# A change to a kernel

A Trainium2 kernel in raw Bass. Each change is traced through the code before it is run; then its result is given, and at the end why.

## The inputs

From the reference program:

~~~python
D_MODEL = 1024
BATCH = 1
SEQ = 256
DEPTH = 2
D_MIX = D_MODEL
RET_HEADS = 4
RET_HEAD_DIM = 128
RET_WIDTH = RET_HEADS * RET_HEAD_DIM
RET_CHUNK = 128
GDN_HEADS = 4
GDN_HEAD_DIM = 128
GDN_WIDTH = GDN_HEADS * GDN_HEAD_DIM
GDN_CHUNK = 64
CONV_K = 5
D_FF = 2816
MEM_LEN = 256
XATTN_HEADS = 4
XATTN_HEAD_DIM = D_MODEL // XATTN_HEADS
ROPE_BASE = 10000.0
NORM_EPS = 1e-6
N_SUBLAYERS = 4
IN_COLS = 4 * RET_WIDTH + 4 * GDN_WIDTH + 4 * GDN_HEADS
IN_SPLITS = (RET_WIDTH, 2 * RET_WIDTH, 3 * RET_WIDTH, 4 * RET_WIDTH,
             4 * RET_WIDTH + 3 * GDN_WIDTH, 4 * RET_WIDTH + 4 * GDN_WIDTH,
             4 * RET_WIDTH + 4 * GDN_WIDTH + 2 * GDN_HEADS)
DEPTH_2 = 1
CHUNK = 64
D_MIX_2 = D_MODEL
N_GROUPS = 4
GW = D_MIX_2 // N_GROUPS
HEAD_DIM = 64
N_HEADS_GROUP = GW // HEAD_DIM
ATTN_LEFT_CHUNKS = 8
N_BAND = ATTN_LEFT_CHUNKS + 1
REL_CLIP = 256
ATTN_SCALE = HEAD_DIM ** -0.5
NEG_INF = -1e30
RWKV_W_RANK = 32
RWKV_A_RANK = 32
RWKV_G_RANK = 64
LRU_CONV = 4
def setup_inputs(seed=0):
    out = dict(first_inputs(seed))
    for name, value in second_inputs(seed + 1).items():
        if name != "x":
            out[name + "_2"] = value
    return out
def setup_inputs(seed=0):
    import zlib
    import numpy as np
    out = dict(_drawn_inputs(seed))
    spreads = {}
    factors = {'gdn_norm': 3.545,
     'norm_mix_post_2': 2.952,
     'norm_mlp_pre_2': 2.791,
     'norm_mlp_post_2': 3.252,
     'attn_rel_bias_2': 5.705,
     'hgrn_norm_2': 5.191,
     'rwkv_w2_2': 4.658,
     'rwkv_a0_2': 5.795,
     'rwkv_ln_w_2': 5.56,
     'rwkv_ln_b_2': 25.096,
     'lru_conv_b_2': 28.24,
     'lru_wa_2': 139.944,
     'lru_ba_2': 200.0,
     'lru_bx_2': 200.0,
     'lru_wx_2': 34.208,
     'lru_lambda_2': 25.224,
     'lru_conv_w_2': 8.0}
    for name, (base, spread) in spreads.items():
        noise = np.random.default_rng([zlib.crc32(name.encode()), seed]).standard_normal(out[name].shape)
        drawn = base * np.exp(spread * noise) if base else spread * noise
        out[name] = __import__('jax').numpy.asarray(drawn.astype(out[name].dtype))
    for name, factor in factors.items():
        out[name] = (out[name] * factor).astype(out[name].dtype)
    return out
~~~

## The kernel

This version passes the check below. Parts that the changes do not touch are left out, as marked.

~~~python
from contextlib import ExitStack
import numpy as np
import concourse.bass as bass
from concourse import mybir
F32 = mybir.dt.float32
F32R = mybir.dt.float32r
I32 = mybir.dt.int32
ALU = mybir.AluOpType
ACT = mybir.ActivationFunctionType
AXX = mybir.AxisListType.X
MUL, ADD, SUB, MAX, MIN = ALU.mult, ALU.add, ALU.subtract, ALU.max, ALU.min
P = 128
TOK = 256
NT = TOK // P
D = 1024
KD = D // P
# ... lines 17 to 21 left out
EPS = 1e-6
# ... lines 23 to 25 left out
class Queue:
    def __init__(self, sem):
        self.sem, self.count, self.steps, self.seen = sem, 0, [], {}
    def wait(self, marks):
        for sem, value in marks:
# ... lines 31 to 33 left out
    def do(self, after, *instructions):
        self.wait(after)
        self.steps += [lambda e, f=f: f() for f in instructions[:-1]]
        self.steps.append(lambda e, f=instructions[-1]: f().then_inc(self.sem, 1))
        self.count += 1
        return (self.sem, self.count)
    def last(self):
        return [(self.sem, self.count)] if self.count else []
    def dma(self, after, sem, total, dst, src):
        self.wait(after)
        self.steps.append(lambda e: e.dma_start(dst, src).then_inc(sem, 16))
# ... lines 45 to 48 left out
def shape_constants():
# ... lines 50 to 54 left out
    for name in ("fwd", "bwd"):
        masks = []
        for b in LEVELS:
            m = (i // (2 * b) == j // (2 * b)) & (i % (2 * b) >= b) & (j % (2 * b) < b)
            masks.append(f(m if name == "fwd" else m.T))
# ... lines 60 to 68 left out
    parts["headcol"] = f(i // 64 == np.arange(2)[None, :])
# ... lines 70 to 79 left out
def build(nc, a, out, dbg=None):
    _, const_at = shape_constants()
    with ExitStack() as ctx:
        def sb(name, shape, dt=F32):
            return ctx.enter_context(nc.sbuf_tensor(name, shape, dt))
# ... lines 85 to 87 left out
        V, S, G, T = nc.vector, nc.scalar, nc.gpsimd, nc.tensor
        psum = ctx.enter_context(nc.psum_tensor("psum", [P, 8, 512], F32))
        ring = sb("weight_ring", [P, NSLOT, SLAB])
# ... lines 91 to 93 left out
        x = sb("x", [P, NT, D])
        xnT = sb("xnT", [P, KD, TOK])
        memkT = sb("memkT", [P, KD, TOK])
        memv = sb("memv", [P, NT, D])
        mixT = xnT
        consts = sb("consts", [P, max(e for _, e in const_at.values())])
        gains = sb("gains", [P, 96])
        taps = sb("taps", [P, 120])
        vecs = sb("vecs", [P, 48])
        post_w = sb("post_w", [P, 1, D])
        cosT = sb("cosT", [P, TOK])
        sinT = sb("sinT", [P, TOK])
        ssq = sb("ssq", [P, 4])
        sp_l = sb("softplus_lambda", [P, 2])[:, :]
        lt, lb = sb("lambda_steps", [P, 6]), sb("forget_floor", [P, 8])
        lt, lb = (v[:, :].rearrange("p (a b) -> p a b", b=2) for v in (lt, lb))
        inv_rms = sb("inv_rms", [P, 4])
        softmax_s = sb("softmax_s", [P, 16])
        minus_half = sb("minus_half", [P, 16])
# ... lines 113 to 125 left out
        def carve(*shape):
            n = int(np.prod(shape))
            assert arena_at[0] + n <= ARENA, (arena_at, n)
            v = arena[:, arena_at[0]:arena_at[0] + n]
            arena_at[0] += n
            assert arena_at[0] <= ARENA - keep_tail[0], arena_at
            names = "abcd"[:len(shape)]
            if len(shape) == 1:
                return v
            return v.rearrange(f"p ({' '.join(names)}) -> p {' '.join(names)}",
                               **{names[k]: shape[k] for k in range(1, len(shape))})
        def C(name):
            lo, hi = const_at[name]
            return consts[:, lo:hi]
        ident = C("ident")
# ... lines 141 to 147 left out
        def V_(after, *f):
            return dve.do(after, *f)
        load_sems = {}
        def load(dst, src, after=(), group="setup"):
            if group not in load_sems:
                load_sems[group] = [sem(f"{group}_landed"), 0]
            g = load_sems[group]
            g[1] += 16
            return sp.dma(after, g[0], g[1], dst, src)
        bank_free = [[] for _ in range(8)]
# ... lines 158 to 163 left out
        def slab(src, rows, cols):
# ... lines 165 to 168 left out
            mark = sp.dma(slot_free[s], slot_landed[s], slot_loads[s], view, src)
# ... lines 170 to 174 left out
        def mm(o, l, r, start=True, stop=True):
            return lambda: T.matmul(o, l, r, start=start, stop=stop)
# ... lines 177 to 180 left out
        def project_T(w, c0, srcT, after, banks=(4, 5, 6, 7)):
# ... lines 182 to 188 left out
        def project_N(w, c0, srcT, after, n=256, banks=(4, 5, 6, 7)):
# ... lines 190 to 214 left out
        def split(src, hi, lo, after):
            mh = act.do(after, lambda: S.copy(hi, src))
            return V_([mh], lambda: V.tensor_tensor(lo, src, hi.bitcast(F32), SUB))
        cuts = [0]
        class SplitStream:
# ... lines 220 to 222 left out
            def load(self, n):
                self.loaded = [slab(*source) for source in self.sources[:n]]
# ... lines 225 to 272 left out
        load(x[:, :, :], a["x"][0].rearrange("(t p) d -> p t d", p=P), group="first")
        load(consts[:, 0:P], a["consts"][:, 0:P], group="first")
        flat_rows = lambda v: v.rearrange("a b c -> (a b c)" if len(v.shape) == 3 else "a b -> (a b)").rearrange("(r c) -> r c", c=P)
        r = 0
        for name in ("norm_pre", "mem_norm", "norm_mix_pre_2", "norm_mlp_pre_2"):
            v = flat_rows(a[name])
            first = load(staging[r:r + v.shape[0], :], v, group="first")
            r += v.shape[0]
        half_set = pool.do([], lambda: G.memset(minus_half[:, :], -0.5))
        t0 = pe.do([first], tr(psum[:, 4, 0:96], staging[0:96, :]))
        gains_set = V_([t0], lambda: V.tensor_copy(gains[:, :], psum[:, 4, 0:96]))
        bank_free[4] = [gains_set]
        for q in (pe, act, pool, dve):
            q.wait([first, gains_set, half_set])
# ... lines 287 to 293 stand in the diff
            load(late_staging[0:120, 0, :], a["gdn_conv"].rearrange("l j (r c) -> (l j r) c", c=P))
# ... lines 295 to 301 stand in the diff
                r += v.shape[0]
            vec_at["end"] = r
# ... lines 304 to 311 stand in the diff
            n = vec_at["end"]
            b, free = take()
            t0 = pe.do(free, tr(psum[:, b, 0:120], late_staging[0:120, 0, :]), tr(psum[:, b, 256:256 + n], late_staging[0:n, 1, :]))
            m = V_([t0], lambda: V.tensor_copy(taps[:, :], psum[:, b, 0:120]),
                   lambda: V.tensor_copy(vecs[:, 0:n], psum[:, b, 256:256 + n]))
            bank_free[b] = [m]
            for q in (dve, act):
                q.wait([m])
            yield
            yield from rotary_tables()
            yield from recurrent_constants()
        def vec(name, k=0):
            c = vec_at[name] + k
            return vecs[:, c:c + 1]
        def inverse_root(dst, src, after, scale, eps=EPS, gain=1.0):
# ... lines 327 to 332 stand in the diff
            return root
        def normed_columns(src, scaled, dstT, gain_at, t, root, split_too, banks, held):
            marks = []
            for g in range(2):
                half = slice(512 * g, 512 * g + 512)
                m = act.do([root], lambda half=half: S.mul(scaled[:, t, half], src[:, t, half], inv_rms[:, t:t + 1]))
                b, free = take(banks)
                mt = pe.do([m] + free, *[tr(psum[:, b, P * j:P * j + P],
                                            scaled[:, t, P * (4 * g + j):P * (4 * g + j + 1)]) for j in range(4)])
                c = gain_at + 4 * g
                piece = dstT[:, 4 * g:4 * g + 4, P * t:P * t + P]
                mv = V_([mt] + held, lambda b=b, piece=piece, c=c: V.tensor_tensor(
                    piece, psum[:, b, :].rearrange("p (j n) -> p j n", j=4),
                    gains[:, c:c + 4].unsqueeze(2).to_broadcast([P, 4, P]), MUL))
                bank_free[b] = [mv]
                marks.append((g, piece, mv))
            ready = []
            for g, piece, mv in marks:
                if split_too:
                    hi, lo = (x_hl[:, i, 4 * g:4 * g + 4, P * t:P * t + P] for i in range(2))
                    mh = act.do([mv] + held, lambda hi=hi, piece=piece: S.copy(hi, piece))
# ... lines 354 to 356 left out
        def norm_T(src, dstT, gain_at, scaled, after, split_too=False, banks=(4, 5, 6, 7)):
            roots = [normed_rows(src, scaled, t, after[t]) for t in range(NT)]
            ready = [normed_columns(src, scaled, dstT, gain_at, t, roots[t], split_too, banks, []) for t in range(NT)]
            return [ready[0][0], ready[1][0]], [ready[0][1], ready[1][1]]
        def recurrent_constants():
            lam = vecs[:, vec_at["lru_lambda_2"]:vec_at["lru_lambda_2"] + 2]
            e_, z_, q_ = lt[:, 0], lt[:, 1], lt[:, 2]
            ml = act.do([], lambda: S.activation(e_, lam, ACT.Abs))
            ml = act.do([ml], lambda: S.activation(e_, e_, ACT.Exp, scale=-1.0))
            ml = V_([ml], lambda: V.tensor_scalar(z_, e_, 2.0, None, ADD))
            ml = V_([ml], lambda: V.reciprocal(z_, z_))
# ... lines 368 to 380 left out
            lgt = vecs[:, vec_at["hgrn_lb_logits_2"]:vec_at["hgrn_lb_logits_2"] + 2]
            m = V_([], lambda: V.tensor_tensor(lb[:, 0], lgt, lgt, SUB))
            m = act.do([m], lambda: S.activation(lb[:, 0], lb[:, 0], ACT.Exp))
            m = V_([m], lambda: V.reciprocal(lb[:, 1], lb[:, 0]))
# ... lines 385 to 388 left out
        def rotary_tables():
# ... lines 390 to 393 left out
            m = V_([m], lambda: V.tensor_scalar(ang, ang, C("freq"), None, MUL))
# ... lines 395 to 406 left out
        def load_post(src, k):
            return load(post_w[:, k, :], src.partition_broadcast(P), x_marks[0] + x_marks[1], group="post_gain")
        normed = [None]
        def residual(done, wmark, half, following_norm, held=()):
# ... lines 411 to 415 left out
            def length(t):
                m = act.do([done[t]] + held, lambda: S.activation(sc[t], h[t], ACT.Square, accum_out=ssq[:, t:t + 1]))
                return inverse_root(inv_rms[:, t:t + 1], ssq[:, t:t + 1], [m], 1.0 / D, gain=half)
            def add(t, root):
                ma = V_([root, wmark], lambda: V.scalar_tensor_tensor(sc[t][:, 0], h[t][:, 0], inv_rms[:, t:t + 1], w[:, 0], MUL, MUL))
                mp = pool.do([ma], lambda: G.tensor_tensor(x[:, t, 0:512], x[:, t, 0:512], stage_scratch[:, t, 0:512], ADD))
# ... lines 422 to 437 left out
        def dump(name, tile, marks):
            if dbg and name in dbg:
                load(dbg[name], tile, marks + dve.last() + act.last() + pool.last() + pe.last(), group="dump")
# ... lines 441 to 449 left out
        def ffn(stream, post_src, following_norm, aside=iter(())):
# ... lines 451 to 458 left out
            for i in range(n_groups):
# ... lines 460 to 474 left out
                for j, (b, m) in enumerate(evac):
                    ma = act.do([m] + h32_read[j], lambda b=b, j=j: S.activation(silu[:, j, :], psum[:, b, 0:256], ACT.Silu))
# ... lines 477 to 498 left out
        def inverses(systems, size, per, masks, levels, fill, LM, W, taken, banks):
# ... lines 500 to 504 left out
            eye = ident[0:p, 0:p].unsqueeze(1).to_broadcast([p, per, size])
# ... lines 506 to 508 left out
            for n in range(len(levels)):
                last = n == len(levels) - 1
                for s, st in enumerate(state):
                    mk = C(masks[s])[0:p, P * n:P * n + size].unsqueeze(1).to_broadcast([p, per, size])
                    lmm = pool.do(st["lm"] + lm_read[s], lambda s=s, st=st, mk=mk: G.tensor_tensor(
# ... lines 514 to 525 left out
                    st["w"] = act.do([m] + st["w_read"], lambda s=s, bv=bv: S.copy(W[0:p, s], bv))
# ... lines 527 to 530 left out
                for s, st in enumerate(state):
                    b2, b2v, free2 = bank()
                    m2 = pe.do([st["w"]] + free2 + st["x"], *[mm(b2v[:, h, :], st["X"][:, h, :], W[0:p, s, h, :]) for h in range(per)])
                    st["w_read"] = [m2]
# ... lines 535 to 538 left out
                    st["xt"] = [V_([m2], lambda st=st, b2v=b2v: V.tensor_tensor(st["XT"], st["XT"], b2v, SUB))]
# ... lines 540 to 545 left out
        def softplus(dst, src, scratch, after):
            m = act.do(after, lambda: S.activation(scratch, src, ACT.Abs))
            m = act.do([m], lambda: S.activation(scratch, scratch, ACT.Exp, scale=-1.0))
            m = act.do([m], lambda: S.activation(scratch, scratch, ACT.Ln, bias=1.0))
            return V_([m], lambda: V.scalar_tensor_tensor(dst, src, 0.0, scratch, MAX, ADD))
        WORK8 = tuple(range(8))
        def mixer(l, following):
            stage_start(held)
            w = a["w_in"][l]
            W = 512
            BANKS = (2, 3, 4, 5, 6, 7)
            mix = carve(NT, D)
            ready = normed[0][0] + normed[0][1]
            colN = lambda c0, n=256: project_N(w, c0, xnT, ready, n, banks=BANKS)
            colT = lambda c0: project_T(w, c0, xnT, ready, banks=BANKS)
# ... lines 561 to 567 left out
            m = act.do([m], lambda b=b: S.copy(abT, psum[0:16, b, 0:256]))
# ... lines 569 to 573 left out
            m = V_([m], lambda: V.tensor_tensor(g_a, ab[:, :, 0:8], dtb[:, 8 * l:8 * l + 8].unsqueeze(1).to_broadcast([P, NT, 8]), ADD))
            m = softplus(g, g_a, sp_s, [m])
            gm = V_([m, mea], lambda: V.scalar_tensor_tensor(g, g, -1.0, ea.unsqueeze(1).to_broadcast([P, NT, 8]), MUL, MUL))
            raw = carve(12, TOK + 4)
            qkv = carve(12, TOK)
            zero = pool.do([], lambda: G.memset(raw[:, :, 0:2], 0.0), lambda: G.memset(raw[:, :, TOK + 2:TOK + 4], 0.0))
            silu_done = []
            for i in range(6):
                b, pv, m = colT(4 * W + 256 * i)
                if i == 0:
                    mload = load(memv[:, :, :], a["mem"][0].rearrange("(t p) d -> p t d", p=P), held, group="memory")
                if i == 2:
                    wmark = load_post(a["norm_post"][l, 1], 0)
                m = act.do([m, zero], lambda i=i, pv=pv: S.copy(raw[:, 2 * i:2 * i + 2, 2:TOK + 2], pv))
# ... lines 588 to 591 left out
                for j in range(1, 5):
                    mc = [V_([mc[c - 2 * i]], lambda c=c, j=j, tap=tap: V.scalar_tensor_tensor(
# ... lines 594 to 599 left out
                silu_done.append(act.do([mc], lambda i=i: S.activation(qkv[:, 2 * i:2 * i + 2, :], qkv[:, 2 * i:2 * i + 2, :], ACT.Silu)))
# ... lines 601 to 617 left out
            for i in range(4):
# ... lines 619 to 623 left out
                pv = psum[:, b, :].rearrange("p (a b) -> p a b", a=2)
# ... lines 625 to 660 left out
            L, X, XT = carve(4, 4, P), carve(4, 4, P), carve(4, 4, P)
# ... lines 662 to 667 left out
            for c, (d, t) in enumerate(combos):
# ... lines 669 to 673 left out
                m2 = V_([m1], *[lambda h=h, c=c, bv=bv: V.tensor_scalar(dec[:, 1, h, :], bv[:, h, :], Gn[:, c, h:h + 1], 0.0, SUB, MIN) for h in range(4)])
# ... lines 675 to 712 left out
            def rotary(i):
                src, rot_s = qr[:, 2 * i:2 * i + 2, :], pt_ring[i % 2]
                b, free = take(BANKS)
                pv = psum[:, b, :].rearrange("p (a b) -> p a b", a=2)
                m = pe.do([r_marks[("r", i)]] + free, mm(psum[:, b, :], C("rotate"), src.rearrange("p a b -> p (a b)")))
                ms = V_([m] + ret["pt"][i % 2], lambda: V.tensor_tensor(rot_s, pv, sinT[:, :].unsqueeze(1).to_broadcast([P, 2, TOK]), MUL))
# ... lines 719 to 722 left out
            def retain(h):
# ... lines 724 to 726 left out
                m = V_([m], lambda: V.scalar_tensor_tensor(dh, C("behind"), gb, dh, MUL, ADD))
# ... lines 728 to 741 left out
            def retained(t):
# ... lines 743 to 746 left out
                m = V_(ret["o"] + before, lambda: V.tensor_reduce(mu, bv, AXX, ADD))
                m = V_([m], lambda: V.tensor_scalar(mu, mu, 1.0 / HD, None, MUL))
                mc = V_([m] + ret["decay"][0] + ret["decay"][1], lambda: V.tensor_tensor(o, bv, bc(mu), SUB))
                bank_free[t] = [mc]
                ms = act.do([mc] + ret["pt"][0] + before, lambda: S.activation(sq_r, o, ACT.Square))
                mr = V_([ms], lambda: V.tensor_reduce(var, sq_r, AXX, ADD))
                mr = inverse_root(var, var, [mr], 1.0 / HD)
                m = V_([mr], lambda: V.tensor_tensor(o, o, bc(var), MUL))
                m = pool.do([m, r_marks[("g", 0)], r_marks[("g", 1)]], lambda: G.tensor_tensor(ret_o[:, t], ret_o[:, t], rg[:, t, :], MUL))
                ret["ln"] = [m]
            fills = [] + mem_jobs
            for i in range(4):
                fills.append(lambda i=i: keep(*colT(256 * i), qr[:, 2 * i:2 * i + 2, :], ("r", i)))
            for i in range(2):
                fills.append(lambda i=i: keep(*colN(2 * W + 256 * i), rv[:, :, 256 * i:256 * i + 256], ("v", i)))
                fills += [lambda i=i: rotary(2 * i), lambda i=i: rotary(2 * i + 1)]
            for i in range(2):
                fills.append(lambda i=i: keep(*colN(3 * W + 256 * i), rg[:, :, 256 * i:256 * i + 256], ("g", i), ACT.Silu))
                fills += [lambda i=i: retain(2 * i), lambda i=i: retain(2 * i + 1)]
            for i in range(2):
                fills.append(lambda i=i: keep(*colN(7 * W + 256 * i), z[:, :, 256 * i:256 * i + 256], ("z", i), ACT.Silu))
                fills.append(lambda i=i: retained(i))
            z_ready = []
            def gain_z():
                for t in range(NT):
                    zt = z[:, t, :].rearrange("p (h n) -> p h n", h=4)
                    z_ready.append(pool.do([r_marks[("z", 0)], r_marks[("z", 1)]], lambda zt=zt: G.tensor_tensor(
                        zt, zt, gnw[:, P * l:P * l + P].unsqueeze(1).to_broadcast([P, 4, P]), MUL)))
# ... lines 775 to 781 left out
            xts = inverses([(L[:, c], X[:, c], XT[:, c], [lmarks[c]]) for c in range(4)], P, 4,
                           ["fwd", "fwd", "bwd", "bwd"], LEVELS, fill,
# ... lines 784 to 789 left out
            out_step, out_finish = project_out(a["w_out"][l], mixT)
            retained_T = to_T(ret_o, mixT, ret["ln"], range(4))
# ... lines 792 to 794 left out
            for c, (d, t) in enumerate(combos):
# ... lines 796 to 801 left out
                if t != first[d]:
# ... lines 803 to 805 left out
                    m = act.do([m], lambda c=c, bv2=bv2: S.copy(wT[:, c], bv2))
# ... lines 807 to 811 left out
            for d in range(2):
# ... lines 813 to 817 left out
                m = act.do([m] + list(kbm.values()) + list(ktm.values()), lambda d=d, bv=bv: S.copy(state[:, d], bv))
# ... lines 819 to 828 left out
            for t in range(NT):
# ... lines 830 to 840 left out
                ms = act.do([m] + list(wm.values()), lambda sq=sq, bv=bv: S.activation(sq, bv, ACT.Square))
                mr = V_([ms], lambda sq=sq, t=t: V.tensor_reduce(r4[:, t], sq, AXX, ADD))
                mr = inverse_root(r4[:, t], r4[:, t], [mr], 1.0 / HD)
# ... lines 844 to 849 left out
            mixed = to_T(mix[:, :, W:2 * W], mixT, mix_marks, range(4, 8))
            arena_free = everything()
            done = out_finish(mixed)
# ... lines 853 to 857 left out
        def to_T(src, dstT, after, tiles=range(KD), banks=(4, 5, 6, 7)):
            marks = []
            tiles = list(tiles)
            for t in range(NT):
                for g in range(0, len(tiles), 4):
                    n = min(4, len(tiles) - g)
                    b, free = take(banks)
                    m = pe.do((after[t] if isinstance(after[0], list) else after) + free, *[tr(psum[:, b, P * j:P * j + P], src[:, t, P * (g + j):P * (g + j + 1)]) for j in range(n)])
                    m = V_([m], lambda b=b, g=g, t=t, n=n: V.tensor_copy(
                        dstT[:, tiles[g]:tiles[g] + n, P * t:P * t + P], psum[:, b, 0:P * n].rearrange("p (j n) -> p j n", j=n)))
                    bank_free[b] = [m]
                    marks.append(m)
            return marks
        def cross_sources(l):
            return [columns(a["xattn_q"][l], 256 * i) for i in range(4)] + [rows(a["xattn_o"][l], 2 * i) for i in range(4)]
        def cross(l, stream):
# ... lines 874 to 879 left out
            def query(i):
                b, pv, m = split_project_T(stream, ready)
                m = act.do([m] + ready[0] + ready[1], lambda: S.copy(qT[:, 2 * i:2 * i + 2, :], pv))
# ... lines 883 to 886 left out
            scale = 256 ** -0.5
            def weigh(h):
# ... lines 889 to 891 left out
                pv = psum[:, b, :].rearrange("p (t m) -> p t m", t=2)
                m = V_([m], lambda: V.tensor_reduce(top[:, h], pv, AXX, MAX))
                m = V_([m], lambda: V.tensor_scalar(top[:, h], top[:, h], -scale, None, MUL))
                for t in range(NT):
                    m = act.do([m], lambda t=t: S.activation(prob[:, h, t, :], pv[:, t, :], ACT.Exp, bias=top[:, h, t:t + 1],
                                                             scale=scale, accum_out=total[:, h, t:t + 1]))
                bank_free[b] = [m]
                m = V_([m], lambda: V.reciprocal(total[:, h], total[:, h]))
# ... lines 900 to 907 left out
            def attend(h):
# ... lines 909 to 911 left out
                m = act.do([m], lambda: S.copy(oT[:, 2 * h:2 * h + 2, :], psum[:, b, :].rearrange("p (j t) -> p j t", j=2)))
# ... lines 913 to 957 left out
        plan["ffn1", 0].load(3)
# ... lines 959 to 971 left out
        def mixer2(following):
# ... lines 973 to 978 left out
            A0, H0, R0, U0 = 0, 768, 1792, 2688
            ready = normed[0][0] + normed[0][1]
            colT = lambda c0: project_T(w, c0, xnT, ready, banks=WORK8)
            colN = lambda c0: project_N(w, c0, xnT, ready, banks=WORK8)
            def kept(job, dst, fn=None, after=(), **kw):
                b, pv, m = job
                if fn is None:
                    m = act.do([m] + list(after), lambda: S.copy(dst, pv))
                else:
                    m = act.do([m] + list(after), lambda: S.activation(dst, pv, fn, **kw))
                bank_free[b] = [m]
                return m
            def half_sums(src, after, banks=WORK8):
                b, free = take(banks)
                m = pe.do(list(after) + free, mm(psum[:, b, :], C("half"), src))
                return b, psum[:, b, :].rearrange("p (j t) -> p j t", j=2), m
            qa, ka, va = carve(2, TOK), carve(2, TOK), carve(NT, 256)
            marks = {}
            def attention_in():
                b, pv, m = colT(A0)
                marks["q"] = act.do([m], lambda pv=pv: S.mul(qa, pv, 64 ** -0.5))
                bank_free[b] = [marks["q"]]
# ... lines 1001 to 1007 stand in the diff
                b, pv, m = colT(H0 + 256)
                m1 = act.do([m], lambda pv=pv: S.activation(fb, pv, ACT.Sigmoid))
                m2 = act.do([m1], lambda pv=pv: S.activation(kb, pv, ACT.Sigmoid, scale=-1.0))
                bank_free[b] = [m2]
                marks["hf"] = V_([m2], *[lambda j=j: V.tensor_scalar(fb[:, j, :], fb[:, j, :], lb[:, 3, j:j + 1], lb[:, 2, j:j + 1], MUL, ADD) for j in range(2)],
                                 *[lambda j=j: V.tensor_scalar(kb[:, j, :], kb[:, j, :], lb[:, 3, j:j + 1], None, MUL) for j in range(2)])
# ... lines 1014 to 1020 stand in the diff
            pm = []
            for i in range(3):
                pm.append(kept(colT(R0 + 256 * i), pc[:, 2 * i:2 * i + 2, 1:TOK + 1]))
            s, wv, landed = slab(*columns(w, R0 + 768, P))
            b, free = take(WORK8)
            m = pe.do([landed] + free + ready, *[mm(psum[:, b, 0:256], wv[:, k, :], xnT[:, k, :], k == 0, k == KD - 1) for k in range(KD)])
            slot_free[s] = [m]
            m = act.do([m], lambda b=b: S.copy(pc[:, 6, 1:TOK + 1], psum[:, b, 0:256]))
            bank_free[b] = [m]
# ... lines 1030 to 1034 left out
            for h in range(4):
                load(reach[:, h, :], bass.AP(rb.tensor, h * 513 + 1, [[1, P], [1, 384]]), group="small2")
            lora = C("bwd")[:, 512:768]
            load(lora[0:32, :], a["rwkv_w2_2"][0], group="small2")
            load(lora[32:64, :], a["rwkv_a2_2"][0], group="small2")
            load(lora[64:128, :], a["rwkv_g2_2"][0], group="small2")
            gate_w = carve(2, 2, P)
            zm = pool.do([], lambda: G.memset(gate_w, 0.0))
            for k, name in enumerate(("lru_wa_2", "lru_wx_2")):
                for n in range(4):
                    small2 = load(gate_w[64 * (n % 2):64 * (n % 2) + 64, k, n // 2, 64 * (n % 2):64 * (n % 2) + 64],
# ... lines 1046 to 1048 left out
            xm = V_([m], *[lambda k=k: V.scalar_tensor_tensor(xs[:, k, :], xs[:, k, :], vec("rwkv_mu_2", k), pc[:, k, 1:TOK + 1], MUL, ADD)
# ... lines 1050 to 1053 left out
            kk, k2, t1 = carve(2, TOK), carve(2, TOK), carve(2, TOK)
            flat = lambda v: v.rearrange("p j t -> p (j t)")
            m = V_([xm], *[lambda j=j: V.tensor_scalar(kk[:, j, :], kT0[:, j, :], vec("rwkv_k_k_2", j), None, MUL) for j in range(2)])
            m2 = V_([m], lambda: V.tensor_tensor(t1, kk, kk, MUL))
            b, pv, m2 = half_sums(flat(t1), [m2])
            m2 = act.do([m2], lambda pv=pv: S.activation(t1, pv, ACT.Sqrt))
            bank_free[b] = [m2]
            m2 = V_([m2], lambda: V.tensor_scalar(t1, t1, 1e-12, None, MAX))
            m2 = V_([m2], lambda: V.reciprocal(t1, t1))
            kkm = V_([m2], lambda: V.tensor_tensor(kk, kk, t1, MUL))
            lw, aT, gT = carve(2, TOK), carve(2, TOK), carve(2, TOK)
# ... lines 1065 to 1070 left out
            m = act.do([ml], *[lambda j=j, b=b: S.activation(lw[:, j, :], psum[:, b, 256 * j:256 * j + 256], ACT.Sigmoid, bias=vec("rwkv_w0_2", j)) for j in range(2)])
            bank_free[b] = [m]
            lwm = V_([m], lambda: V.tensor_scalar(lw, lw, -float(np.exp(-0.5)), None, MUL))
            (b, ml) = banks3[1]
            am = act.do([ml], *[lambda j=j, b=b: S.activation(aT[:, j, :], psum[:, b, 256 * j:256 * j + 256], ACT.Sigmoid, bias=vec("rwkv_a0_2", j)) for j in range(2)])
            bank_free[b] = [am]
            (b, ml) = banks3[2]
            gm = act.do([ml], lambda b=b: S.copy(gT, psum[:, b, :].rearrange("p (j t) -> p j t", j=2)))
            bank_free[b] = [gm]
            recurrence_query()
            m = V_([am], *[lambda j=j: V.tensor_scalar(k2[:, j, :], aT[:, j, :], 1.0, vec("rwkv_k_a_2", j), SUB, MUL) for j in range(2)])
# ... lines 1082 to 1084 left out
            cum, ecum, eneg, eprev = carve(2, TOK), carve(2, TOK), carve(2, TOK), carve(2, TOK)
            cm = V_([lwm], *[lambda j=j: V.tensor_tensor_scan(cum[:, j, :], C("resets"), lw[:, j, :], 0.0, MUL, ADD) for j in range(2)])
            m = V_([cm], lambda: V.tensor_tensor(eprev, cum, lw, SUB))
            e1 = act.do([cm], lambda: S.activation(ecum, cum, ACT.Exp))
            e2 = act.do([cm], lambda: S.activation(eneg, cum, ACT.Exp, scale=-1.0))
            e3 = act.do([m], lambda: S.activation(eprev, eprev, ACT.Exp))
            alpha, betaT, khat, rhat = eprev, carve(2, TOK), carve(2, TOK), carve(2, TOK)
            alm = pool.do([e3, kkm], lambda: G.tensor_tensor(alpha, eprev, kk, MUL))
            m = pool.do([kkm, am, e2], lambda: G.tensor_tensor(betaT, kk, aT, MUL))
            btm = pool.do([m], lambda: G.tensor_tensor(betaT, betaT, eneg, MUL))
            khm = pool.do([k2m, e2], lambda: G.tensor_tensor(khat, k2, eneg, MUL))
            rhm = pool.do([e1, xm], lambda: G.tensor_tensor(rhat, rT, ecum, MUL))
            natb, natk, natv = carve(4, 256), carve(4, 256), carve(4, 256)
            natm = []
            for src, dst, dep, sign in ((betaT, natb, btm, -1.0), (khat, natk, khm, 1.0), (vT, natv, xm, 1.0)):
                for half in range(2):
                    b, free = take(WORK8)
                    m = pe.do([dep] + free, *[tr(psum[0:64, b, 256 * c + P * j:256 * c + P * j + P],
                                                 src[:, j, 128 * half + 64 * c:128 * half + 64 * c + 64]) for c in range(2) for j in range(2)])
                    m = act.do([m], lambda dst=dst, half=half, b=b, sign=sign: S.mul(
                        dst[0:64, 2 * half:2 * half + 2, :], psum[0:64, b, :].rearrange("p (c n) -> p c n", c=2), sign))
# ... lines 1106 to 1110 left out
            for s2 in range(2):
                for key, left, right, dst, mask in (("L", alpha, betaT, Lr, None), ("A", khat, alpha, Ak, "before"),
                                                    ("B", betaT, rhat, Rb, "upto"), ("K", khat, rhat, Rk, "upto")):
                    for e in range(2):
# ... lines 1115 to 1119 left out
                                                                for n in range(4)])
                        o = dst[0:64, s2].rearrange("p (n e) s -> p e n s", e=2)[:, e]
                        if mask is None:
                            m = act.do([m], lambda o=o, bv=bv: S.copy(o, bv))
                        else:
                            m = V_([m], lambda o=o, bv=bv, mask=mask: V.tensor_tensor(
                                o, bv, C(mask)[0:64, 0:64].unsqueeze(1).to_broadcast([64, 4, 64]), MUL))
                        bank_free[b] = [m]
                        if key == "B":
                            m = pool.do([m], lambda o=o: G.tensor_scalar(o, o, -1.0, None, MUL))
# ... lines 1130 to 1136 stand in the diff
                b, free = take(WORK8)
                ops = [mm(psum[:, b, 0:128], qa[hb:hb + 64, j, 0:128], ka[hb:hb + 64, j, 0:128], True, False),
                       mm(psum[:, b, 0:128], C("flip"), reach[:, h, 128:256], False, True),
                       mm(psum[:, b, 128:384], qa[hb:hb + 64, j, 128:256], ka[hb:hb + 64, j, :], True, False),
                       mm(psum[:, b, 128:384], C("flip"), reach[:, h, 0:256], False, True)]
                m = pe.do([marks["q"], marks["k"], small2] + free, *ops)
                yield
                m = V_([m], lambda b=b: V.tensor_tensor(psum[:, b, 64:128], psum[:, b, 64:128], C("barred"), ADD),
                       lambda b=b: V.tensor_tensor(psum[:, b, 320:384], psum[:, b, 320:384], C("barred"), ADD))
                m = V_([m], lambda b=b: V.tensor_reduce(top[:, h, 0:1], psum[:, b, 0:128], AXX, MAX),
                       lambda b=b: V.tensor_reduce(top[:, h, 1:2], psum[:, b, 128:384], AXX, MAX))
# ... lines 1148 to 1153 left out
                mr = V_([m], lambda: V.reciprocal(total[:, h], total[:, h]))
# ... lines 1155 to 1157 left out
                m = act.do([m], lambda b=b: S.copy(PTa[:, h], psum[:, b, 0:384].rearrange("p (a b) -> p a b", a=3)))
# ... lines 1159 to 1161 left out
                m = pe.do([m, marks["v"]] + free, mm(psum[:, b, 0:64], PTa[:, h, 0, :], va[:, 0, 64 * h:64 * h + 64]),
                          *[mm(psum[:, b, 64:128], PTa[:, h, 1 + k, :], va[:, k, 64 * h:64 * h + 64], k == 0, k == 1) for k in range(2)])
                m = V_([m, mr], *[lambda b=b, t=t: V.tensor_scalar(ya[:, t, 64 * h:64 * h + 64], psum[:, b, 64 * t:64 * t + 64],
                                                                  total[:, h, t:t + 1], None, MUL) for t in range(2)])
                bank_free[b] = [m]
                marks[("ya", h)] = m
                yield
            xd, conv = carve(2, TOK + 3), kT0
            gr, gi, yd = (shaped(v, 2) for v in (C("ahead"), C("behind"), C("bwd")[:, 0:512]))
            def lru():
                z0 = pool.do([], lambda: G.memset(xd[:, :, 0:3], 0.0))
                m = kept(colT(U0), xd[:, :, 3:TOK + 3])
                yield
                mg = kept(colT(U0 + 256), yd, ACT.Gelu_apprx_tanh)
                for j in range(2):
                    mc = V_([m, z0, k2m], lambda j=j: V.tensor_scalar(conv[:, j, :], xd[:, j, 0:TOK], vec("lru_conv_w_2", j),
                                                                 vec("lru_conv_b_2", j), MUL, ADD))
                    for n in range(1, 4):
                        mc = V_([mc], lambda j=j, n=n: V.scalar_tensor_tensor(conv[:, j, :], xd[:, j, n:n + TOK],
                                                                              vec("lru_conv_w_2", 2 * n + j), conv[:, j, :], MUL, ADD))
                yield
                for k, dst, name in ((0, gr, "lru_ba_2"), (1, gi, "lru_bx_2")):
                    b, free = take(WORK8)
                    m = pe.do([mc, small2] + free, *[mm(psum[:, b, 256 * j:256 * j + 256], gate_w[:, k, j, :], conv[:, j, :]) for j in range(2)])
                    m = act.do([m], *[lambda j=j, b=b, dst=dst, name=name: S.activation(
                        dst[:, j, :], psum[:, b, 256 * j:256 * j + 256], ACT.Sigmoid, bias=vec(name, j)) for j in range(2)])
# ... lines 1188 to 1190 left out
                mi = pool.do([m, mc], lambda: G.tensor_tensor(gi, gi, conv, MUL))
                th, aa = conv, xd[:, :, 0:TOK]
                m1 = act.do([mu_, mi], lambda: S.activation(th, gr, ACT.Tanh))
                m2 = act.do([mu_, mc], lambda: S.activation(aa, gr, ACT.Exp, scale=-1.0))
                m3 = pool.do([m2], lambda: G.tensor_tensor(gr, aa, aa, MUL))
                yield
                m3 = V_([m3, m1], lambda: V.scalar_tensor_tensor(th, gr, 1.0, th, ADD, MUL))
                m3 = act.do([m3], lambda: S.activation(th, th, ACT.Sqrt))
                m3 = pool.do([m3], lambda: G.tensor_tensor(gi, gi, th, MUL))
                m3 = V_([m3, m2], *[lambda j=j: V.tensor_tensor_scan(gr[:, j, :], aa[:, j, :], gi[:, j, :], 0.0, MUL, ADD) for j in range(2)])
                marks["yd"] = V_([m3, mg], lambda: V.tensor_tensor(yd, yd, gr, MUL))
# ... lines 1202 to 1219 left out
            xts = inverses([(Lr[0:64, s_], Xr[0:64, s_], XTr[0:64, s_], pair_m["L"][2 * s_:2 * s_ + 2]) for s_ in range(2)],
                           64, 8, ["fwd", "fwd"], LEVELS[:6], fill, LMr, Wr, [], WORK8)
# ... lines 1222 to 1226 left out
            stm = pool.do([], lambda: G.memset(ST, 0.0))
            avm = []
            for c in range(4):
                b, free = take((0, 1))
                m = pe.do(pair_m["A"] + natm + free, *[mm(psum[0:64, b, 64 * h:64 * h + 64], Ak[0:64, c // 2, 4 * (c % 2) + h, :], natv[0:64, c, 64 * h:64 * h + 64]) for h in range(4)])
                m = act.do([m] + inverted, lambda c=c, b=b: S.copy(av[0:64, c, :], psum[0:64, b, 0:256]))
# ... lines 1233 to 1235 left out
            def rwkv_chunk(c):
# ... lines 1237 to 1245 left out
                ms = V_([m], lambda c=c, b=b: V.tensor_copy(sa[0:64, c, :], psum[0:64, b, 0:256]))
                bank_free[b] = [ms]
                yield
                if c < 3:
                    b, free = take((2, 3))
                    m = pe.do([ms] + natm + free, *[op for j in range(2) for op in (
# ... lines 1252 to 1260 left out
                my = pe.do([ms, rw_m["st"]] + pair_m["B"] + pair_m["K"] + free2, *ops)
                mq = act.do([my], lambda c=c, b2=b2: S.copy(yn[0:64, c, :], psum[0:64, b2, 0:256]))
# ... lines 1263 to 1265 left out
                if c < 3:
                    m = V_([m, my], lambda b=b: V.tensor_tensor(ST, psum[:, b, 0:256].rearrange("p (j n) -> p j n", j=2), ST, ADD))
                    bank_free[b] = [m]
                    rw_m["st"] = V_([m], *[lambda j=j, c=c: V.scalar_tensor_tensor(ST[:, j, :], ST[:, j, :], ecum[:, j, 64 * c + 63:64 * c + 64],
                                                                                  C("half"), MUL, MUL) for j in range(2)])
                yield
            scratch = [reach.rearrange("p a b -> p (a b)"), PTa.rearrange("p a b c -> p (a b c)")]
            NB, NZ, LAG = 2, 3, 2
            pair = lambda v, n: [v[:, 512 * k:512 * k + 512] for k in range(n)]
            add_b, st_b, z_b = pair(scratch[0], 2), [scratch[0][:, 1024:1536], flat(aT)], pair(scratch[1], 3)
            attended = [marks[("ya", h)] for h in range(4)] + [btm, k2m]
            z_read = [attended for _ in range(NZ)]
            s_read = [attended for _ in range(NB)]
            a_read = [attended for _ in range(NB)]
            yb_bank = 7
            exact = w_hl[:, NHL - 1, 1, SLAB - 1280:]
# ... lines 1282 to 1288 stand in the diff
            fz = V_([marks["hf"]], lambda: V.memset(fb[:, :, 0:1], 0.0))
            for v in range(64 + LAG):
                if v < 64:
                    b = 4 + v % 3
                    free = bank_free[b]
                    pick = picks[v % 2]
                    mp = act.do(pick_read[v % 2], lambda v=v, pick=pick: S.copy(
                        pick.rearrange("p (h k) -> p h k", h=2), ident.rearrange("p (h v) -> p h v", h=2)[:, :, v:v + 1].to_broadcast([P, 2, 64])))
                    mi = pe.do([mp, ib_cut] + free, mm(psum[:, b, :], pick, ib_hl[0], True, False), mm(psum[:, b, :], pick, ib_hl[1], False, True))
                    pick_read[v % 2] = [mi]
                    k, kz = v % NB, v % NZ
                    ma = V_([mi, marks["hf"]] + a_read[k], lambda k=k, b=b: V.tensor_tensor(add_b[k], flat(kb), psum[:, b, :], MUL))
                    ms = V_([ma, fz] + s_read[k], lambda k=k: V.tensor_tensor_scan(st_b[k], flat(fb), add_b[k], 0.0, MUL, ADD))
                    a_read[k] = [ms]
                    mz = pool.do([ms, marks["hq"]] + z_read[kz], lambda k=k, kz=kz: G.tensor_tensor(z_b[kz], st_b[k], flat(qb), MUL))
                    s_read[k] = [mz]
                    zm_[v] = mz
# ... lines 1306 to 1313 stand in the diff
                if v == 50:
                    for _ in chunk_steps:
                        pass
                    m1 = act.do([marks["yd"]], lambda: S.copy(mixT[:, 6:8, :], yd))
                    early = to_T(ya, mixT, [marks[("ya", h)] for h in range(4)], (0, 1), (0, 1))
# ... lines 1319 to 1335 stand in the diff
            m = act.do([m, e1, e2], lambda b=b: S.copy(yT, psum[:, b, :].rearrange("p (j t) -> p j t", j=2)))
            bank_free[b] = [m]
            b, pv, ms = half_sums(flat(yT), [m], (4, 5, 6))
            m = V_([ms, m], lambda pv=pv: V.scalar_tensor_tensor(yT, pv, -1.0 / 64, yT, MUL, ADD))
# ... lines 1340 to 1349 stand in the diff
            b, pv, ms = half_sums(flat(t1), [ms], (4, 5, 6))
            ms = V_([ms], lambda pv=pv: V.tensor_tensor(t1, pv, vT, MUL))
# ... lines 1352 to 1358 stand in the diff
                hl_free[k] = arena_free
            following.ahead(3)
            held[:] = everything()
            residual(done, wmark, 1.0, (88, True), arena_free)
        def relu2_mlp(stream):
            stage_start(held)
            stream.ahead(3)
            wmark = load_post(a["norm_mlp_post_2"][0], 0)
            scaled = carve(NT, D)
            n_groups = MLP // 256
# ... lines 1369 to 1372 left out
            for i in range(n_groups):
                b, pv, m = split_project_T(stream, ready)
                hv, g = h32[:, i % 2], i % NH
                m = act.do([m] + (h_ready[i - 2:i - 1] if i > 1 else []), lambda hv=hv, pv=pv: S.activation(hv, pv, ACT.Relu))
# ... lines 1377 to 1424 left out
~~~

## The check

Each version is built for the chip and then run in the instruction-level simulator with its race detector on. The run must end, and the outputs must be finite and agree with the reference within bounds. A version can fail by a data race, a semaphore race, a deadlock, NaN or inf, wrong values, a read of memory that it has not written, or a refusal by the build. The simulator fills memory that was never written with NaN and refuses most reads of bytes that still belong to an earlier tile.

## Change 1, to the kernel above

~~~diff
--- before.py
+++ after.py
@@ -287,7 +287,7 @@
         vec_at = {}
         posi = sb("posi", [P, TOK], I32)
         lg, alog, dtb = sb("lg", [P, 16]), sb("alog", [P, 16]), sb("dtb", [P, 16])
-        gnw, hgn = sb("gnw", [P, 2 * P]), sb("hgn", [P, 256])
+        gnw = sb("gnw", [P, 2 * P])
         late_staging = memv[:, 0, 0:256].rearrange("p (a b) -> p a b", a=2)
         def late_loads():
             load(consts[:, P:], a["consts"][:, P:])
@@ -295,7 +295,7 @@
             r = 0
             for name in ("rwkv_mu_2", "rwkv_w0_2", "rwkv_a0_2", "rwkv_k_k_2", "rwkv_k_a_2", "rwkv_r_k_2",
                          "rwkv_ln_w_2", "rwkv_ln_b_2", "lru_conv_w_2", "lru_conv_b_2", "lru_ba_2",
-                         "lru_bx_2", "lru_lambda_2", "hgrn_lb_logits_2"):
+                         "lru_bx_2", "lru_lambda_2", "hgrn_lb_logits_2", "hgrn_norm_2"):
                 v = flat_rows(a[name])
                 load(late_staging[r:r + v.shape[0], 1, :], v)
                 vec_at[name] = r
@@ -304,8 +304,7 @@
             load(posi[:, :], a["positions"].partition_broadcast(P))
             for dst, name in ((lg, "ret_log_gamma"), (alog, "gdn_a_log"), (dtb, "gdn_dt_bias")):
                 load(dst[:, :], a[name].rearrange("l d h -> (l d h)").partition_broadcast(P))
-            load(gnw[:, :], a["gdn_norm"].rearrange("l d -> (l d)").partition_broadcast(P))
-            return load(hgn[:, :], a["hgrn_norm_2"].rearrange("l d -> (l d)").partition_broadcast(P))
+            return load(gnw[:, :], a["gdn_norm"].rearrange("l d -> (l d)").partition_broadcast(P))
         def late_setup(landed):
             for q in (pe, dve, act, pool):
                 q.wait([landed])
@@ -327,6 +326,9 @@
             p, n = dst.shape
             m = V_(after, lambda: V.tensor_scalar(dst, src, scale / gain ** 2, eps / gain ** 2, MUL, ADD))
             return pool.do([m], lambda: G.tensor_tensor(dst, dst, minus_half[0:p, 0:n], ALU.pow))
+        def inverse_root_wide(dst, src, after, scale, eps):
+            m = V_(after, lambda: V.tensor_scalar(dst, src, scale, eps, MUL, ADD))
+            return pool.do([m], lambda: G.tensor_tensor(dst, dst, minus_half[:, 0:1].to_broadcast([P, 512]), ALU.pow))
         def normed_rows(src, scaled, t, after):
             m = act.do(after, lambda: S.activation(scaled[:, t, :], src[:, t, :], ACT.Square, accum_out=ssq[:, t:t + 1]))
             root = inverse_root(inv_rms[:, t:t + 1], ssq[:, t:t + 1], [m], 1.0 / D)
@@ -1001,7 +1003,7 @@
                 marks["k"] = kept(colT(A0 + 256), ka)
                 marks["v"] = kept(colN(A0 + 512), va)
             qb, fb, ib, kb = carve(2, TOK), carve(2, TOK), carve(2, TOK), carve(2, TOK)
-            gbn = carve(NT, 256)
+            gbT = carve(2, TOK)
             def recurrence_query():
                 marks["hq"] = kept(colT(H0), qb, ACT.Silu)
             def recurrence_gates():
@@ -1014,7 +1016,7 @@
             def recurrence_values():
                 marks["hi"] = kept(colT(H0 + 512), ib)
             def recurrence_gate():
-                marks["hg"] = kept(colN(H0 + 768), gbn, ACT.Silu)
+                marks["hg"] = kept(colT(H0 + 768), gbT, ACT.Silu)
             pc = carve(7, TOK + 1)
             xs = carve(7, TOK)
             zc = pool.do([], lambda: G.memset(pc[:, :, 0:1], 0.0))
@@ -1130,7 +1132,7 @@
                         pair_m[key].append(m)
             prob = shaped(pc.rearrange("p a b -> p (a b)")[:, 0:1536], 4, 3)
             PTa = carve(4, 3, P)
-            ya, yb = carve(NT, 256), eneg
+            ya = carve(NT, 256)
             top, total = carve(4, 2), carve(4, 2)
             def attention_head(h):
                 hb, j = 64 * (h % 2), h // 2
@@ -1282,7 +1284,9 @@
             ib_hl, picks = [exact[:, 0:512], exact[:, 512:1024]], [exact[:, 1024:1152], exact[:, 1152:1280]]
             ib_cut = split(flat(ib), *ib_hl, [marks["hi"]])
             pick_read = [[], []]
-            yv = psum[:, yb_bank, :].rearrange("p (t j v h) -> p t j v h", t=2, j=2, h=2)
+            strip = C("fwd")[:, 0:192]
+            strip_set = pool.do([], lambda: G.memset(strip, 0.0), lambda: G.memset(strip[0:64, 64:65], 1.0),
+                                lambda: G.memset(strip[64:128, 128:129], 1.0))
             yb_free = list(bank_free[yb_bank])
             chunk_steps = (None for c in range(4) for _ in rwkv_chunk(c))
             zm_ = {}
@@ -1306,8 +1310,7 @@
                     bank_free[b] = [ma]
                 if v >= LAG:
                     n = v - LAG
-                    my = pe.do([zm_[n]] + yb_free, *[mm(yv[:, t, j, n, :], z_b[n % NZ][:, 256 * j + P * t:256 * j + P * t + P], C("headcol"))
-                                                     for j in range(2) for t in range(2)])
+                    my = pe.do([zm_[n], strip_set] + yb_free, mm(psum[:, yb_bank, :], strip[:, 64 - n:192 - n], z_b[n % NZ], n == 0, n == 63))
                     z_read[n % NZ] = [my]
                 if v % 2:
                     next(chunk_steps, None)
@@ -1319,17 +1322,16 @@
                     out_step, out_finish = project_out(a["w_out_2"][0], mixT, (0, 3, 1, 2))
                 if v in (52, 56):
                     out_step(v // 56, early + [m1])
-            ybh = yb.rearrange("p t (h v) -> p t h v", h=4)
-            sq4, r8 = lw.rearrange("p t (h v) -> p t h v", h=4), carve(NT, 4)
-            src = psum[:, yb_bank, :].rearrange("p (t j v h) -> p t j h v", t=2, j=2, h=2)
-            m = act.do([my], *[lambda t=t, j=j: S.copy(ybh[:, t, 2 * j:2 * j + 2, :], src[:, t, j]) for t in range(2) for j in range(2)])
-            bank_free[yb_bank] = [m]
-            m2 = act.do([m], lambda: S.activation(sq4, ybh, ACT.Square))
-            m2 = V_([m2], lambda: V.tensor_reduce(r8, sq4, AXX, ADD))
-            m2 = inverse_root(r8.rearrange("p t h -> p (t h)"), r8.rearrange("p t h -> p (t h)"), [m2], 1.0 / 64)
-            m = V_([m2], lambda: V.tensor_tensor(ybh, ybh, r8.unsqueeze(3).to_broadcast([P, NT, 4, 64]), MUL))
-            m = V_([m], lambda: V.tensor_tensor(yb, yb, hgn[:, :].unsqueeze(1).to_broadcast([P, NT, 256]), MUL))
-            ybm = V_([m, marks["hg"]], lambda: V.tensor_tensor(yb, yb, gbn, MUL))
+            sq_b, gained = scratch[1][:, 0:512], flat(gbT)
+            ygt = V_([marks["hg"]], *[lambda j=j: V.tensor_scalar(gbT[:, j, :], gbT[:, j, :], vec("hgrn_norm_2", j), None, MUL) for j in range(2)])
+            m = act.do([my], lambda: S.activation(sq_b, psum[:, yb_bank, :], ACT.Square))
+            b, pv, m = half_sums(sq_b, [m], (4, 5, 6))
+            m2 = inverse_root_wide(sq_b, psum[:, b, :], [m], 1.0 / 64, EPS)
+            bank_free[b] = [m2]
+            m2 = V_([m2, ygt], lambda: V.tensor_tensor(sq_b, sq_b, gained, MUL))
+            ybm = V_([m2, my], lambda: V.tensor_tensor(mixT[:, 2:4, :], psum[:, yb_bank, :].rearrange("p (j t) -> p j t", j=2),
+                                                       sq_b.rearrange("p (j t) -> p j t", j=2), MUL))
+            bank_free[yb_bank] = [ybm]
             yT = cum
             b, free = take((4, 5, 6))
             m = pe.do(rw_m["y"] + free, *[tr(psum[:, b, 256 * j + 64 * c:256 * j + 64 * c + 64], yn[0:64, c, P * j:P * j + P]) for j in range(2) for c in range(4)])
@@ -1340,10 +1342,8 @@
             bank_free[b] = [m]
             ms = act.do([m], lambda: S.activation(t1, yT, ACT.Square))
             b, pv, ms = half_sums(flat(t1), [ms], (4, 5, 6))
-            ms = V_([ms], lambda pv=pv: V.tensor_scalar(t1, pv, 1.0 / 64, 64 * 1e-5, MUL, ADD))
+            ms = inverse_root_wide(flat(t1), psum[:, b, :], [ms], 1.0 / 64, 64 * 1e-5)
             bank_free[b] = [ms]
-            ms = act.do([ms], lambda: S.activation(t1, t1, ACT.Sqrt))
-            ms = V_([ms], lambda: V.reciprocal(t1, t1))
             m = V_([m, ms], lambda: V.tensor_tensor(yT, yT, t1, MUL))
             m = V_([m], *[lambda j=j: V.tensor_scalar(yT[:, j, :], yT[:, j, :], vec("rwkv_ln_w_2", j), vec("rwkv_ln_b_2", j), MUL, ADD) for j in range(2)])
             ms = V_([m], *[lambda j=j: V.scalar_tensor_tensor(t1[:, j, :], rT[:, j, :], vec("rwkv_r_k_2", j), k2[:, j, :], MUL, MUL) for j in range(2)])
@@ -1352,7 +1352,7 @@
             bank_free[b] = [ms]
             m = V_([ms], lambda: V.tensor_tensor(yT, yT, t1, ADD))
             m = V_([m, gm], lambda: V.tensor_tensor(mixT[:, 4:6, :], yT, gT, MUL))
-            mixed = [m] + to_T(yb, mixT, [ybm], (2, 3))
+            mixed = [m, ybm]
             arena_free = everything()
             done = out_finish(mixed)
             for k in range(NHL):
~~~

### Trace

1. The diff, in order.
   - `hgn` and its load go. `hgrn_norm_2` joins the rows staged into `vecs`.
   - `late_loads` now returns the `gnw` load's mark.
   - `inverse_root_wide` is added: a Vector affine step, then a Pool `pow` over 512 columns.
   - `gbn` (token-major) becomes `gbT` (feature-major), filled by `colT`.
   - `yb`, which aliased `eneg`, goes.
   - `strip` is made over `C("fwd")[:, 0:192]` by three Pool memsets.
   - Four small matmuls per `n` in bank 7 become one 128x512 matmul that accumulates over `n`.
   - The HGRN tail is rewritten in `sq_b`, and `mixT[:, 2:4, :]` is written directly.
   - The RWKV norm's `Sqrt` and reciprocal become a wide root.
   - `mixed` becomes `[m, ybm]`.

2. Do the staged rows fit? `rwkv_mu_2` is indexed with k in 0..6, matching the seven pieces of `pc`, so it gives 7 rows. Seven two-row vectors bring 14, for 21. `lru_conv_w_2` has 4 taps of 2 rows, for 29. `lru_conv_b_2`, `lru_ba_2`, `lru_bx_2`, `lru_lambda_2` and the logits add 10, for 39. The norm filled 256 columns of `hgn`, so it adds 2, for 41. `vecs` has 48 columns, the staging has 128 partitions, and the transpose output ends at column 256+41=297 of 512. It fits.

3. Does the shorter load list still cover everything? `load` adds 16 to the group total, and the last call returns that total. One load is gone and its 16 with it; two rows are loaded in another call of the same group. `late_setup` makes PE, Vector, Scalar and Pool wait for the returned mark, which is now the final total. Each count is full, so no partial DMA completion satisfies it.

4. Layout of the gate. `colT(H0 + 768)` returns a view of the same shape as for `qb`, [P, 2, 256], with features on partitions. `kept` copies it through Silu into `gbT`, `carve(2, TOK)`, which is 512 words like `gbn`. Feature 128j+p corresponds to `vec("hgrn_norm_2", j)` at partition p, because each row of 128 became one column. The gain multiply waits for `marks["hg"]`; its two instructions touch separate j halves.

5. Who owns the bytes of `strip`? `consts` has been loaded and Pool has waited on that load. In `inverses` the mask `mk` from `C(masks[s])` is read by `G.tensor_tensor`, on Pool. All of `inverses` is issued before `strip_set`, on the same Pool queue. The Trainium skill's GPSIMD engine reference gives each core its own 16 partitions and its own share of consecutive instructions, the next started after the previous. Mask read and memset at one partition belong to one core, so on a chip a late mask read cannot meet the zeroing. `mixer2` follows the mixers of the first model as far as the names show; `relu2_mlp` prints no use of the masks. Whether omitted scratch in `mixer2` overlays `fwd` is not printed.

6. Are the three memsets ordered with one another? They are one `do`: zero the 192 columns, set `[0:64, 64:65]`, set `[64:128, 128:129]`, and only the last increments. The second and third overlap the first at the same partitions, therefore on the same cores, which take their shares in order. The hazard named by the skill needs a reader of partitions that another core wrote; there is no such reader here. The increment on the third fires when all eight cores are done with it, and each core had done the first two before that. `my` waits for `strip_set`. Partition starts 0 and 64 with 64 partitions are regular.

7. Arithmetic of the strip matmul. Output row m is the sum over p of `strip[p, 64-n+m] * z[p, col]`.
   - n=0: slice 64:192. Column 64 is m=0 for p<64; column 128 is m=64 for p>=64.
   - n=31: slice 33:161. Ones at m=31 and m=95.
   - n=63: slice 1:129. Column 64 is m=63; column 128 is m=127.

   Each n fills rows n and 64+n and adds zero to the others. Columns are (j, t), rows are (h, v), which is feature order 128j+64h+v. All slices lie in 0:192. The output is 512 fp32, one bank.

8. Accumulation state. `start` is set only at n=0, at v=2, and `stop` at n=63, at v=65. The first matmul clears bank 7's bits in all four quadrants and overwrites all 512 columns; later ones add. Any foreign write in bank 7 between would spoil this. `mi` uses banks 4 + v%3, so 4..6; the printed chunk takes use (0,1) and (2,3); `early` uses (0,1). The banks of `project_out` are not printed, but bank 7 also had to hold the earlier columns through v=52 and v=56 before, so a data overwrite there would have spoiled those too. `yb_free` covers former readers.

9. z ring. `z_b[n % 3]` is read by `my`, and `z_read` gates its next Pool write. v=63 writes slot 0; n=61, 62 and 63 read slots 1, 2 and 0. The last `my` waits for `zm_[63]`.

10. Reusing slot 0 as `sq_b`. Scalar `Square` waits for the last `my`, and that PE mark follows the Pool write and every previous matmul, since matmuls complete in order. It reads bank 7 in PSUM and writes 512 words of `PTa`. `half_sums` waits for it. `inverse_root_wide` on Vector waits for the PE mark, overwrites `sq_b` from PSUM, and Pool waits for Vector. Pool touches only SBUF, so the PSUM rule is met.

11. The pow operand is `minus_half[:, 0:1].to_broadcast([P, 512])`, against a [P, 512] `dst`. The first column is filled by `half_set`, which Pool waited for. The eager arguments `dst` and `src` are captured by the function's parameters, so rebinding `b` later does not move them. The input is a mean of squares plus a positive eps, so the power is finite.

12. Final products. `m2` waits for Pool's root and `ygt`. `ybm` waits for `m2` and `my`, with one PSUM input and one SBUF input, which the PSUM rule permits. Can Scalar's and Vector's reads of bank 7 collide? No: `ybm` follows `Square` through PE, Vector and Pool waits. Dividing by 64 with `C("half")` summing over 64 partitions matches the old per-head reduction.

13. `mixT` is `xnT`, so is a projection still reading columns 2:4? The projections were issued on PE before the strip matmuls, and `ybm` follows the last of those. `out_step(0)` and `(1)` take pairs 0 and 3 of `(0, 3, 1, 2)`. `out_finish` gets `[m, ybm]`, the writers of 4:6 and 2:4.

14. RWKV norm: `flat(t1)` is read by the half-sum matmul, overwritten by Vector after it, raised by Pool, and used under `V_([m, ms])`. The bank is released by the later Pool mark. `yT` on `cum` keeps its waits; without `yb`, `eneg` has one user fewer.

15. Forecast: a pass. The riskiest access is the memset of `strip` over mask bytes with an empty wait list. It is likely closed by Pool's own later waits on `lm_read` in `inverses`, and for PE by `strip_set` in `my`. What remains is the unprinted use of `fwd`, and strictness about the overlapping memsets.

Verdict before the run: it passes the check (chance of passing: 77 in 100).

### Result

The version failed with a data race.

~~~text
RaceCondition: Single-core race (core 0)
WRITE(consts) without proper synchronization with prior op WRITE(consts) which is Pool instruction #209, but this WRITE is only synchronized with Pool instructions through #205.
Prior Instruction I-16765 :  PL Memset out=[dt.float32@consts_set+640:[[4163, 128], [1, 192]]] mode=Const constant=0 
Current Instruction I-16766 :  PL Memset out=[dt.float32@consts_set+704:[[4163, 64], [1, 1]]] mode=Const constant=1065353216 
~~~

## Trying a fix

Both lines of the message name Pool memsets into `consts`. The prior one, #209, starts at +640 and covers 128 partitions by 192 columns: the zeroing of `strip`. The current one starts 64 columns on, at +704, with 64 partitions and the value 1.0: `strip[0:64, 64:65]`, inside the zeroed block. Pool has waited only through #205. The one `strip_set` line issues all three memsets in one `do`, whose wait precedes them and whose increment comes after the last, so nothing orders the fills behind the zeroing. `strip[64:128, 128:129]` has the same fault, and since cores are counted from an operand's start partition, a different core writes it. Step 6 called this safe. The zeroing needs its own increment, waited for before both fills, which are disjoint from each other.

~~~diff
--- before.py
+++ after.py
@@ -1286,5 +1286,6 @@
             pick_read = [[], []]
             strip = C("fwd")[:, 0:192]
-            strip_set = pool.do([], lambda: G.memset(strip, 0.0), lambda: G.memset(strip[0:64, 64:65], 1.0),
+            strip_zero = pool.do([], lambda: G.memset(strip, 0.0))
+            strip_set = pool.do([strip_zero], lambda: G.memset(strip[0:64, 64:65], 1.0),
                                 lambda: G.memset(strip[64:128, 128:129], 1.0))
             yb_free = list(bank_free[yb_bank])
~~~

`strip_zero` counts the finished zeroing and Pool waits for it before either fill, so both overlaps are ordered. The fills touch different partitions and columns and need no wait between them. Pool's count rises by one, but every mark is read from the running count, and no storage is added. The wait cannot deadlock, since it names an earlier Pool instruction. The remaining risk is a fault later in the rewritten tail, such as the broadcast `pow`, that this message hid. Chance of passing: 84 in 100.

The patched version failed with a data race.

~~~text
RaceCondition: Serialization hazard (Pool instruction with Q7 core 0 writing SBUF partitions 64-79 then Pool instruction with Q7 core 4 writing SBUF partitions 64-79): the earlier instruction is Pool instruction #211 and engine Pool is only synchronized with Pool instructions through #209 when the current instruction issues; two Q7 cores both reading, or both writing, the same 16 SBUF partitions at the same time can corrupt data and hang the Pool engine (seen on trn2 hardware). Make the Pool engine wait for the earlier instruction's completion before it issues the current one.
Earlier instruction:
I-16768 :  PL Memset out=[dt.float32@consts_set+267200:[[4163, 64], [1, 1]]] mode=Const constant=1065353216  update:S[pool_steps]++1
Current instruction:
[cut]
~~~

### A second try, on top of the first

The run shows the first fault gone: the zeroing, now #209, is waited for. A second fault that it hid now shows. The earlier instruction is #211, 64 partitions and value 1.0. Its offset 267200 is 64*4163+768, and 768 is 64 columns past the 704 of column 64, so it is `strip[64:128, 128:129]`. Cores are counted from the operand's start partition, so core 0 writes partitions 64-79. The current instruction's text is cut, but the first line says that core 4 writes them while Pool is synchronized only through #209. The likely one is the first printed Pool step behind it, `mz` writing `z_b[0]` on all partitions. `my` waits for `strip_set`; Pool does not. The change's memset starting at partition 64 set this off. Pool must wait for `strip_set` before any later Pool work, so the wait belongs directly behind the fills.

~~~diff
--- before.py
+++ after.py
@@ -1289,4 +1289,5 @@
             strip_set = pool.do([strip_zero], lambda: G.memset(strip[0:64, 64:65], 1.0),
                                 lambda: G.memset(strip[64:128, 128:129], 1.0))
+            pool.wait([strip_set])
             yb_free = list(bank_free[yb_bank])
             chunk_steps = (None for c in range(4) for _ in rwkv_chunk(c))
~~~

Every later Pool instruction now issues after #211 is complete, so cores 0 to 3 no longer share partitions 64 to 127 with the next instruction's cores 4 to 7. The two fills themselves write different partitions. The wait names an earlier Pool mark, adds no increment and cannot deadlock; `my` keeps its own wait. No storage changes. What may still show is a later fault in the rewritten tail, chiefly the 512-column broadcast `pow` or its values. Chance of passing: 86 in 100.

The patched version passed the check.

The pass confirms both waits together: `strip_zero` orders the fills behind the zeroing, and `pool.wait([strip_set])` holds later Pool work until the fills are complete. The run of the first patch reported the second hazard, which the first message had hidden. Which instruction follows the fill in that hazard stays unproven, and the patched version was not run on a chip. The patch cures both faults and keeps the whole strip design; it gives up the overlap of the fills with the next Pool work.

## Why change 1 failed

Two rules decide the case, both from the messages. Overlapping Pool writes need a wait for the earlier one's completion or an explicit drain between them; queue order is not enough.

Before the change neither arose here: the `headcol` matmuls read a loaded constant, and no printed memset touched the mask bytes.

A chip was exposed on both counts, though not clearly by the pair of the first message, where both operands start at partition 0 and each partition falls to one core. The fill that starts at 64 has its core 0 on partitions 64 to 79, which core 4 zeroes in the first memset: a late zero can erase a one, and rows 64 and up of the strip product would lose terms (not run). The second message adds that such a meeting of cores can corrupt data and hang the Pool engine, as seen on trn2 hardware.

The trace in hindsight. Step 6 went wrong. It says the second and third memsets overlap the first "at the same partitions, therefore on the same cores". That took the 16k to 16k+15 map for every operand. It holds for the second memset, which starts at 0, and fails for `strip[64:128, 128:129]`.

The step also looked only for "a reader of partitions that another core wrote". It passed over write after write, and over the Pool instruction that comes after the third memset: "regular" partition starts were taken for harmless ones. The printed `do` showed the first gap before the run: one `self.wait(after)`, then bare instructions, with `then_inc` only on the last. That increment orders `my` behind all three memsets, since by the Trainium skill's GPSIMD engine reference an instruction completes only when all eight cores are done. It does not order the memsets among themselves, since only the last one increments, nor Pool's next work, because `strip_set` was given to PE alone.

Step 15 named "strictness about the overlapping memsets" as a remainder yet ranked it below a pass. Step 5 leaned on the same core map for the mask reads; the patched version keeps an empty wait list for the zeroing, and that memset did not fail there. Step 3 calls the load list shorter, which is wrong: the loop over the names gains one `load` call for the one that goes, so the group total is unchanged. Its conclusion that each count is full stands. The counts in steps 2 and 7 recount correctly.

To carry over. When a change puts several Pool instructions in one `do`, compare their operands for overlap, writes against writes included, and require a completion wait or an explicit drain between any two that overlap where at least one writes. Count the cores from each operand's start partition, since a slice starting at 64 is served by different cores than the whole tile, and check the Pool instructions before and after it as well, even where they touch other bytes.
